# A change to a kernel

A Trainium2 kernel in Tile. Each change is traced through the code before it is run; then its result is given, and at the end why.

## The inputs

From the reference program:

~~~python
D_MODEL = 1024
BATCH = 1
SEQ = 1024
DEPTH = 2
DEC_BATCH = 1
DEC_SEQ = 32
PAST_LEN = 256
CHUNK = 64
N_A_LAYERS = DEPTH // 2
N_B_LAYERS = DEPTH - N_A_LAYERS
A_EXPAND = 128
A_HEADS = D_MODEL // A_EXPAND
A_DK = A_EXPAND
A_DV = D_MODEL // A_HEADS
B_HEAD_DIM = 64
B_Q_HEADS = D_MODEL // B_HEAD_DIM
B_KV_HEADS = 4
B_GROUP = B_Q_HEADS // B_KV_HEADS
WINDOW = 128
WIN_CHUNKS = WINDOW // CHUNK
D_FF = -(-8 * D_MODEL // (3 * 256)) * 256
ROPE_THETA = 10000.0
NORM_EPS = 1e-6
kernel_name = "hgrn2_yoco_swa_sink_stream_step"
F32 = jnp.float32
_drawn_inputs = setup_inputs
def setup_inputs(seed: int = 0) -> dict:
    key = jax.random.key(seed)
    ks = jax.random.split(key, 24)
    nrm = jax.random.normal
    D = D_MODEL
    QW = B_Q_HEADS * B_HEAD_DIM
    KVW = B_KV_HEADS * B_HEAD_DIM
    return {
        "x_prompt": nrm(ks[0], (BATCH, SEQ, D), F32),
        "x_sample": nrm(ks[1], (DEC_BATCH, DEC_SEQ, D), F32),
        "state_hgrn": 0.5 * nrm(ks[2], (N_A_LAYERS, DEC_BATCH, A_HEADS, A_DK, A_DV), F32),
        "cache_k": nrm(ks[3], (DEC_BATCH, WINDOW, B_KV_HEADS, B_HEAD_DIM), F32),
        "cache_v": nrm(ks[4], (DEC_BATCH, WINDOW, B_KV_HEADS, B_HEAD_DIM), F32),
        "norm_mix_pre": 1.0 + 0.05 * nrm(ks[5], (DEPTH, D), F32),
        "norm_mix_post": 1.0 + 0.05 * nrm(ks[6], (DEPTH, D), F32),
        "norm_ffn_pre": 1.0 + 0.05 * nrm(ks[7], (DEPTH, D), F32),
        "norm_ffn_post": 1.0 + 0.05 * nrm(ks[8], (DEPTH, D), F32),
        "w_ffn_in": nrm(ks[9], (DEPTH, D, 2 * D_FF), F32) * D ** -0.5,
        "w_ffn_out": nrm(ks[10], (DEPTH, D_FF, D), F32) * D_FF ** -0.5,
        "w_a_in": nrm(ks[11], (N_A_LAYERS, D, 4 * D), F32) * D ** -0.5,
        "a_lower_bound": 0.1 * nrm(ks[12], (DEPTH, D), F32),
        "a_out_norm": 1.0 + 0.05 * nrm(ks[13], (N_A_LAYERS, A_HEADS, A_DV), F32),
        "w_a_out": nrm(ks[14], (N_A_LAYERS, D, D), F32) * D ** -0.5,
        "kv_norm": 1.0 + 0.05 * nrm(ks[15], (D,), F32),
        "w_kv": nrm(ks[16], (D, 2 * KVW), F32) * D ** -0.5,
        "w_b_q": nrm(ks[17], (N_B_LAYERS, D, QW), F32) * D ** -0.5,
        "b_sinks": 0.5 * nrm(ks[18], (N_B_LAYERS, B_Q_HEADS), F32),
        "w_b_out": nrm(ks[19], (N_B_LAYERS, QW, D), F32) * QW ** -0.5,
    }
def setup_inputs(seed=0):
    import zlib
    import numpy as np
    out = dict(_drawn_inputs(seed))
    spreads = {}
    factors = {'b_sinks': 8.0}
    for name, (base, spread) in spreads.items():
        noise = np.random.default_rng([zlib.crc32(name.encode()), seed]).standard_normal(out[name].shape)
        drawn = base * np.exp(spread * noise) if base else spread * noise
        out[name] = __import__('jax').numpy.asarray(drawn.astype(out[name].dtype))
    for name, factor in factors.items():
        out[name] = (out[name] * factor).astype(out[name].dtype)
    return out
~~~

## The kernel

This version passes the check below. Parts that the changes do not touch are left out, as marked.

~~~python
import numpy as np
from contextlib import ExitStack, nullcontext
import concourse.bass as bass
import concourse.bacc as bacc
import concourse.tile as tile
from concourse import bass_utils, mybir
F32 = mybir.dt.float32
F32R = mybir.dt.float32r
BF16 = mybir.dt.bfloat16
I32 = mybir.dt.int32
U8 = mybir.dt.uint8
AF = mybir.ActivationFunctionType
ALU = mybir.AluOpType
AX = mybir.AxisListType
PSUM = bass.MemoryType.PSUM
D = 1024
KT = 8
NP = 1024
NS = 32
NT = NP + NS
BL = [(0, 384), (384, 384), (768, 288)]
NB = 3
EPS = 1e-6
NF = 22
FBLK = [2, 4, 4, 4, 4, 4]
# ... lines 26 to 46 left out
    assert o == 704
    return m
def build(nc, tc, I, O, dbg=None):
    ctx = ExitStack()
    dbg = dbg or {}
    mult, add, sub, mn = ALU.mult, ALU.add, ALU.subtract, ALU.min
# ... lines 53 to 59 stand in the diff
        return p, p.__enter__()
    def close(p):
        p.__exit__(None, None, None)
    def tt(tag, bufs):
        return tp.tile([128, 384], F32, tag=tag, name=tag, bufs=bufs)
    def mmps():
        return pm.tile([128, 512], F32, tag="mm", name="mm")
    def tmp(bufs=4):
        return tp.tile([128, 384], F32, tag="tmp", name="tmp", bufs=bufs)
    ident = cp.tile([128, 128], F32, name="ident")
    nc.sync.dma_start(ident, I["ident"])
    pv = cp.tile([128, 96], F32, name="pv")
    nc.sync.dma_start(pv, I["pv"])
# ... lines 73 to 77 left out
    def wunit(src, scale=None, lo=None):
        st = wp.tile([128, 1024], F32, tag="wst", name="wst", bufs=2)
        nc.sync.dma_start(st, src)
        wh = wp.tile([128, 1024], F32R, tag="wh", name="wh", bufs=4)
# ... lines 82 to 90 left out
    def wpair(arr, i, scale=None, lo=None):
        return [wunit(arr[2 * i + k], None if scale is None else (scale, 4 * k), lo) for k in range(2)]
    last_mm = [None]
    def mm_fm(ps, W, units, col, ah, al, nk=4, width=256, k_off=0):
        n = len(units) * nk * 3
        i = 0
        for u, (wh, wl) in enumerate(units):
            for k in range(nk):
                c = k * width + col
                h, l = wh[:, c:c + 128], wl[:, c:c + 128]
                a, b = ah(k_off + u * nk + k), al(k_off + u * nk + k)
                for (w, x) in ((h, a), (h, b), (l, a)):
                    last_mm[0] = nc.tensor.matmul(ps[:, :W], w, x, start=i == 0, stop=i == n - 1)
                    i += 1
    def mm_tm(ps, rows, units, xh, xl, t0):
        n = 24
        i = 0
        for u, (wh, wl) in enumerate(units):
            for k in range(4):
                h, l = wh[:, k * 256:k * 256 + 256], wl[:, k * 256:k * 256 + 256]
                kt = u * 4 + k
                a, b = xh[:, kt, t0:t0 + rows], xl[:, kt, t0:t0 + rows]
                for (x, w) in ((a, h), (b, h), (a, l)):
                    last_mm[0] = nc.tensor.matmul(ps[:rows, :256], x, w, start=i == 0, stop=i == n - 1)
                    i += 1
    def after_dense():
        return nullcontext() if last_mm[0] is None else tc.issue_after(last_mm[0].ins)
    def newton(dst, ss, n, cnt, wtag):
        v = tp.tile([128, n], F32, tag=wtag + "v", name="nv", bufs=2)
        t = tp.tile([128, n], F32, tag=wtag + "t", name="nt", bufs=2)
        nc.vector.tensor_scalar(v, ss, 1.0 / cnt, EPS, mult, add)
        nc.vector.tensor_scalar(dst.bitcast(I32), v.bitcast(I32), -0.5, float(0x5f3759df), mult, add)
        nc.vector.tensor_scalar(v, v, -0.5, None, mult)
        for _ in range(3):
            nc.vector.tensor_tensor(t, dst, dst, mult)
            nc.vector.tensor_tensor(t, t, v, mult)
            nc.vector.scalar_tensor_tensor(dst, t, 1.5, dst, add, mult)
    def newacc(b):
        acc = tt("acc", 2)
        if BL[b][1] < 384:
            nc.gpsimd.memset(acc[:, BL[b][1]:], 1.0)
        return acc
    def sq_acc(acc, W, src, first):
        if first:
            nc.scalar.activation(acc[:, :W], src, AF.Square)
        else:
            q = tmp()
            nc.scalar.activation(q[:, :W], src, AF.Square)
            nc.gpsimd.tensor_tensor(acc[:, :W], acc[:, :W], q[:, :W], add)
    def rstd(acc, r):
        ps = mmps()
        with after_dense():
            for j in range(3):
                nc.tensor.matmul(ps[:, j:j + 1], acc[:, j * 128:(j + 1) * 128], ones[:, 0:1], start=True, stop=True)
        newton(r, ps[:, 0:3], 3, D, "n3")
    def rbcast(dst, r, W):
        dm = tt("dm", 1).rearrange("p (a b) -> p a b", a=3)
        nc.vector.tensor_tensor(dm, ident.unsqueeze(1).broadcast_to([128, 3, 128]),
                                r.unsqueeze(2).broadcast_to([128, 3, 128]), mult)
        ps = mmps()
        with after_dense():
            nc.tensor.matmul(ps[:, :W], ones, dm.rearrange("p a b -> p (a b)")[:, :W], start=True, stop=True)
        nc.scalar.copy(dst[:, :W], ps[:, :W])
    def newx(b):
        W = BL[b][1]
        xh = xp.tile([128, KT, W], F32R, tag=f"xh{b}", name=f"xh{b}")
        xl = xp.tile([128, KT, W], F32R, tag=f"xl{b}", name=f"xl{b}")
        return xh, xl
    def put_x(b, k, src, xs, wname):
        W = BL[b][1]
        xh, xl = xs
        if wname is None:
            nc.scalar.copy(xh[:, k, :], src)
            nc.vector.tensor_tensor(xl[:, k, :], src, xh[:, k, :].bitcast(F32), sub)
        else:
            nc.scalar.activation(xh[:, k, :], src, AF.Copy, scale=pcol(wname, k))
            nc.vector.scalar_tensor_tensor(xl[:, k, :], src, pcol(wname, k), xh[:, k, :].bitcast(F32), mult, sub)
    def prenorm(b, acc):
        W = BL[b][1]
        r = cp.tile([128, 3], F32, tag=f"rt{b}", name=f"rt{b}")
        rstd(acc, r)
# ... lines 172 to 174 left out
    def postnorm(b, mix, acc, w2, xold, wnext, spill, yout, done):
        W = BL[b][1]
        r2 = tp.tile([128, 3], F32, tag="r2", name="r2", bufs=2)
        rstd(acc, r2)
        yield
        rb2 = tt("rb2", 1)
        rbcast(rb2, r2, W)
        yield
        if yout is None:
            xs = newx(b)
            nacc = newacc(b)
        dst = spill if yout is None else yout
        for k in range(KT):
            xo = tt("xo", 3)
            nc.sync.dma_start(xo[:, :W], xold[:, k, :])
            t = tmp()
            nc.vector.scalar_tensor_tensor(t[:, :W], mix(k), pcol(w2, k), rb2[:, :W], mult, mult)
            nc.vector.tensor_tensor(xo[:, :W], t[:, :W], xo[:, :W], add)
            if yout is None:
                put_x(b, k, xo[:, :W], xs, wnext)
                sq_acc(nacc, W, xo[:, :W], k == 0)
            nc.sync.dma_start(dst[:, k, :], xo[:, :W])
        if yout is None:
            done(xs, None, None)
            yield
            r = cp.tile([128, 3], F32, tag=f"rt{b}", name=f"rt{b}")
            rstd(nacc, r)
            yield
            rb = cp.tile([128, W], F32, tag=f"rb{b}", name=f"rb{b}")
            rbcast(rb, r, W)
            done(xs, r, rb)
    def ffn(L, nx, post, wmix, w2, xold, wnext, spill, yout, res):
# ... lines 207 to 209 left out
        def fin_mm(j, b):
            if j not in wu:
                wu[j] = wpair(I[f"wfi{L}"], j)
# ... lines 213 to 215 left out
            xh, xl = nx[b][0]
            pa, pb = mmps(), mmps()
# ... lines 218 to 220 left out
        def fin_ev(j, b, pa, pb):
            c0, W = BL[b]
# ... lines 223 to 240 left out
        ps = fin_mm(0, 2)
        for _ in post:
# ... lines 243 to 247 left out
        mix = mp.tile([128, KT, NT], F32, tag="mix", name="mix")
        lu = {}
        def fout(fi, blocks, accs=None, units=None):
            f = FBLK[fi]
            w = 1024 // f
            base = sum(FBLK[:fi])
            for u in units or range(f):
                if accs is None or u not in lu:
                    lu[u] = wunit(I[f"wfo{L}"][base + u])
                unit = lu[u]
                for m in range(w // 128):
                    k = u * (w // 128) + m
                    for b in blocks:
                        c0, W = BL[b]
                        ps = mmps()
                        mm_fm(ps, W, [unit], m * 128, lambda q: gs[base + q][0][:, c0:c0 + W],
                              lambda q: gs[base + q][1][:, c0:c0 + W], nk=f, width=w)
                        dst = mix[:, k, c0:c0 + W]
                        if fi == 0:
                            nc.scalar.copy(dst, ps[:, :W])
                        else:
                            nc.vector.tensor_tensor(dst, dst, ps[:, :W], add)
                        if accs is not None:
                            if k == 0:
                                accs[b] = newacc(b)
                            sq_acc(accs[b], W, dst, k == 0)
        j = 2
        for fi in range(1, len(FBLK)):
            lu.clear()
            for q in range(FBLK[fi]):
                for b in range(NB):
                    fin(j, b)
                if q == 0:
                    fout(fi - 1, range(NB))
                j += 1
        accs = {}
        lu.clear()
        last = len(FBLK) - 1
        def tail(b):
            c0, W = BL[b]
            def done(*r):
                res[b] = r
# ... lines 290 to 319 stand in the diff
    xin = [I[f"x{b}"] for b in range(NB)]
    V, KE = nc.vector, nc.gpsimd
    xs, rts, rbs = [None] * NB, [None] * NB, [None] * NB
    lb = cp.tile([128, 8], F32, name="lb")
    oml = cp.tile([128, 8], F32, name="oml")
# ... lines 325 to 328 left out
    V.tensor_tensor(mx, l0, l1, ALU.max)
    V.tensor_tensor(e0, l0, mx, sub)
    V.tensor_tensor(e1, l1, mx, sub)
    nc.scalar.activation(e0, e0, AF.Exp)
    nc.scalar.activation(e1, e1, AF.Exp)
    V.tensor_tensor(e1, e0, e1, add)
    V.reciprocal(e1, e1)
    V.tensor_tensor(lb, e0, e1, mult)
    V.tensor_scalar(oml, lb, -1.0, 1.0, mult, add)
# ... lines 338 to 360 stand in the diff
            return hp.tile([128, 384], F32, tag=tag, name=tag, bufs=bufs)
        def xload(b, mid=None):
            W = BL[b][1]
            xs[b] = newx(b)
            acc = newacc(b)
            for k in range(KT):
                if k == 4 and mid is not None:
                    mid()
                xo = tt("xo", 3)
                nc.sync.dma_start(xo[:, :W], xin[b][:, k, :])
                put_x(b, k, xo[:, :W], xs[b], "mix_pre0")
                sq_acc(acc, W, xo[:, :W], k == 0)
            yield
            r = rts[b] = cp.tile([128, 3], F32, tag=f"rt{b}", name=f"rt{b}")
            rstd(acc, r)
            yield
            rb = rbs[b] = cp.tile([128, W], F32, tag=f"rb{b}", name=f"rb{b}")
            rbcast(rb, r, W)
        first_units = [wunit(I["wfq"][0])]
        xl0 = xload(0, lambda: first_units.append(wunit(I["wfq"][1])))
        next(xl0)
        msk = hp.tile([128, 704], U8, name="msk")
        for c in (0, 352):
            mf = tmp()
            nc.sync.dma_start(mf[:, :352], I["msk"][:, c:c + 352])
            nc.vector.tensor_copy(msk[:, c:c + 352], mf[:, :352])
        NAT = 6
        atp = [hp.tile([128, 128], F32, name=f"atp{i}") for i in range(NAT)]
        ats = hp.tile([32, 32], F32, name="ats")
        for t in atp + [ats]:
# ... lines 391 to 393 left out
        state = [hp.tile([128, 128], F32, name=f"state{h}") for h in range(8)]
        def vproj(p, b):
            units = wpair(I["wi"], p, lo=None)
            W = BL[b][1]
            vt = vts[p, b] = hp.tile([128, 3, 256], F32, tag="vt", name="vt", bufs=2)
            for jl in range(3):
                rows = min(128, W - jl * 128)
                ps = mmps()
                mm_tm(ps, rows, units, xs[b][0], xs[b][1], jl * 128)
                nc.scalar.activation(vt[:rows, jl, :], ps[:rows, :256], AF.Copy, scale=rts[b][:rows, jl:jl + 1])
        def gproj(p, b):
            units = wpair(I["wg"], p, lo=None)
            W = BL[b][1]
            ro = hp.tile([128, 6], F32, tag="ro", name="ro", bufs=2)
            newton(ro, ssq[p, b], 6, 128, "n6")
            for jl in range(3):
                rows = min(128, W - jl * 128)
                ps = mmps()
                mm_tm(ps, rows, units, xs[b][0], xs[b][1], jl * 128)
                sg = hp.tile([128, 256], F32, tag="sg", name="sg", bufs=2)
                rc = rts[b][:rows, jl:jl + 1]
                nc.scalar.activation(sg[:rows], ps[:rows, :256], AF.Sigmoid, scale=rc)
                V.scalar_tensor_tensor(sg[:rows], ps[:rows, :256], rc, sg[:rows], mult, mult)
                for i in range(2):
                    o = o_raw[2 * p + i, b][:rows, jl, :]
                    V.scalar_tensor_tensor(o, sg[:rows, i * 128:i * 128 + 128], ro[:rows, 3 * i + jl:3 * i + jl + 1],
                                           o, mult, mult)
        def stage_a(h, b):
            W = BL[b][1]
            Wp = 384 if W == 384 else 320
            units = first_units if h == b == 0 else wpair(I["wfq"], h, lo=None)
            xh, xl = xs[b]
# ... lines 426 to 446 left out
            t2 = tmp()
# ... lines 448 to 452 left out
        def stage_b(c):
# ... lines 454 to 462 left out
            c["D64"] = D64 = hp.tile([128, 6], F32, tag="D64", name="D64", bufs=2)
# ... lines 464 to 514 left out
        def masked(at, rows, n4, n16, n64, p1, p2, p3):
# ... lines 516 to 518 left out
            for (o0, x0, x1) in ((0, 0, 4), (1, 4, 7), (2, 7, 9), (3, 9, 10)):
                V.copy_predicated(a[:, :, o0:4], m[:, :, x0:x1], d[:, :, x0:x1])
            a = at.rearrange("p (g i) -> p g i", i=16)
            m = msk[:rows, 320:320 + n16 * 24].rearrange("p (g x) -> p g x", x=24)
            d = p2.rearrange("p (g x) -> p g x", x=24)
            for (o0, x0, x1) in ((4, 0, 12), (8, 12, 20), (12, 20, 24)):
                V.copy_predicated(a[:, :, o0:16], m[:, :, x0:x1], d[:, :, x0:x1])
            if n64 == 0:
                V.copy_predicated(at[:, 16:32], msk[:rows, 512:528], p3)
                return
            a = at.rearrange("p (g i) -> p g i", i=64)
            m = msk[:rows, 512:512 + n64 * 96].rearrange("p (g x) -> p g x", x=96)
            d = p3.rearrange("p (g x) -> p g x", x=96)
            for (o0, x0, x1) in ((16, 0, 48), (32, 48, 80), (48, 80, 96)):
                V.copy_predicated(a[:, :, o0:64], m[:, :, x0:x1], d[:, :, x0:x1])
        def stage_c(c):
            b = c["b"]
            Kt, XX, YY, ZZ, K4, K16, K64, Q64 = (c[n] for n in ("K", "XX", "YY", "ZZ", "K4", "K16", "K64", "Q64"))
# ... lines 537 to 544 stand in the diff
                nc.tensor.matmul(pa[:, 320:512], K4[:, cs], YY[:, 8 * q:8 * q + 8, 4:28], start=True, stop=True)
                nc.tensor.matmul(pb[:, 0:192], K16[:, cs], ZZ[:, 2 * q:2 * q + 2, 16:112], start=True, stop=True)
                nc.tensor.matmul(pb[0:64, 192:256], K64[:, q * 128:q * 128 + 64],
                                 Q64[:, q * 128 + 64:q * 128 + 128], start=True, stop=True)
                at = atp[at_i[0] % NAT]
                at_i[0] += 1
                masked(at, 128, 32, 8, 2, pa[:, 0:320], pa[:, 320:512], pb[:, 0:192])
# ... lines 552 to 558 stand in the diff
                nc.tensor.matmul(pa[:32, 400:416], K16[:, 256:288], ZZ[:, 4, 16:32], start=True, stop=True)
                masked(ats, 32, 8, 2, 0, pa[:32, 0:80], pa[:32, 320:368], pa[:32, 400:416])
            c["D128"] = D128 = hp.tile([128, 3], F32, tag="D128", name="D128", bufs=2)
            Qh = Q64[:, :n * 128].rearrange("p (c t i) -> p c t i", t=2, i=64)
            Kh = K64[:, :n * 128].rearrange("p (c t i) -> p c t i", t=2, i=64)
            Dh = c["D64"][:, :2 * n].rearrange("p (c t) -> p c t", t=2)
            V.tensor_tensor(Qh[:, :, 1], Qh[:, :, 1], Dh[:, :, 0:1].broadcast_to([128, n, 64]), mult)
            KE.tensor_tensor(Kh[:, :, 0], Kh[:, :, 0], Dh[:, :, 1:2].broadcast_to([128, n, 64]), mult)
            KE.tensor_tensor(D128[:, :n], Dh[:, :, 0], Dh[:, :, 1], mult)
        def stage_d(c):
            h, b, n = c["h"], c["b"], c["n"]
            hc = (h % 2) * 128
            vt = vts[h // 2, b]
            Q64, K64 = c["Q64"], c["K64"]
            oraw = o_raw[h, b] = hp.tile([128, 3, 128], F32, tag="oraw", name="oraw", bufs=9)
            if h % 2 == 0:
                ssq[h // 2, b] = hp.tile([128, 6], F32, tag="ssq", name="ssq", bufs=2)
# ... lines 576 to 630 stand in the diff
            for p in range(4):
                fill[2 * p].append(lambda p=p, b=b: vproj(p, b))
# ... lines 633 to 667 stand in the diff
    res = [None] * NB
    f0 = ffn(0, nx, post, mbc, "ffn_post0", xs0d, None, xs1d, None, res)
    next(f0)
    apc, ap = pool("ap")
    kbs, kds, vts, cosin = [None] * NB, [None] * NB, [None] * 9, [None] * NB
    xs, rts, rbs = [None] * NB, [None] * NB, [None] * NB
    def take(b):
        xs[b], rts[b], rbs[b] = res[b]
    def split_v(vf, rows, vt):
        vv = vf[:rows].rearrange("p (g d) -> p g d", g=4)
# ... lines 678 to 690 stand in the diff
        nc.vector.tensor_tensor(t2[:, :W], pA[:, :W], sinr[:, :W], mult)
        nc.vector.tensor_tensor(t1[:, :W], pB[:, :W], sinr[:, :W], mult)
# ... lines 693 to 709 stand in the diff
        kb = kbs[b] = ap.tile([128, 4, 512], F32, tag="kb", name="kb", bufs=2)
        for du in range(2):
            rs = slice(du * 64, du * 64 + 64)
            if b > 0:
                nc.sync.dma_start(kb[rs, :, 0:128], kds[b - 1].rearrange("g hf r t -> (hf r) g t")[:, :, 256:384])
            nc.sync.dma_start(kb[rs, :, 128:128 + W], kd.rearrange("g hf r t -> (hf r) g t"))
        if b == 2:
            nc.sync.dma_start(O["kp"], a[:, :, 128:256])
            nc.sync.dma_start(O["ks"][:, :, 96:128], a[:, :, 256:288])
    def vproj1(b):
        W = BL[b][1]
        xh, xl = xs[b]
        units = wpair(I["wv"], 0, scale="kv", lo=None)
        for jl in range(3):
# ... lines 724 to 729 stand in the diff
            if j == 7:
                nc.sync.dma_start(O["vp"], vf)
# ... lines 732 to 742 stand in the diff
    nx = [None] * NB
    with tc.tile_pool(name="aps", bufs=1, space=PSUM, reuse_waits="tile") as aps:
        nsink = ap2.tile([128, 16], F32, name="nsink")
        nc.sync.dma_start(nsink, I["sinks"])
        nc.vector.tensor_scalar(nsink, nsink, -1.0, None, mult)
        mkf = tmp()
        nc.sync.dma_start(mkf, I["mk"])
# ... lines 750 to 752 left out
        nc.sync.dma_start(kc, I["ckd"])
        vcf = tmp()[:, :256]
        nc.sync.dma_start(vcf, I["cv"])
        vc = split_v(vcf, 128, ap2.tile([128, 4, 128], F32R, name="vc"))
        nc.sync.dma_start(O["ks"][:, :, 0:96], I["ckf"][:, :, 32:128])
        nc.sync.dma_start(O["vs"][0:96, :], I["cv"][32:128, :])
# ... lines 759 to 765 stand in the diff
            qt = ap2.tile([128, 2, W], F32, tag="qt", name="qt", bufs=4)
            nc.sync.dma_start(qt, qd.rearrange("pi pr hf r t -> (pr hf r) pi t"))
            qts[b, g] = qt
        def att_s(b, g, jl):
            j = 3 * b + jl
            samp = j == 8
            rows = 32 if samp else 128
            qs = slice(jl * 128, jl * 128 + rows)
            kb = kbs[b]
            if samp:
                keys = [(kc, 0, 128), (kb, 384, 32)]
                vals = [(vc, 128), (vts[8], 32)]
                lo, kend = 0, 160
            elif j == 0:
                keys, vals, lo, kend = [(kb, 128, 128)], [(vts[0], 128)], 128, 256
            else:
                keys, vals, lo, kend = [(kb, jl * 128, 256)], [(vts[j - 1], 128), (vts[j], 128)], 0, 256
            rm = ap2.tile([128, 4], F32, tag="rm", name="rm", bufs=2)
            pss = []
            for pr in range(2):
                ps = aps.tile([128, 512], F32, tag="sc", name="sc", bufs=2)
# ... lines 787 to 802 left out
                pss.append(pvw)
# ... lines 804 to 810 left out
            for hh in (0, 2, 1, 3):
                nc.scalar.activation(P[:rows, hh, lo:kend], pss[hh % 2][:rows, hh // 2, lo:kend], AF.Exp,
                                     bias=ng[:rows, hh:hh + 1], scale=0.125, accum_out=rs[:rows, hh:hh + 1])
            nc.scalar.activation(es[:rows], es[:rows], AF.Exp)
            nc.vector.tensor_tensor(rs[:rows], rs[:rows], es[:rows], add)
            nc.vector.reciprocal(rs[:rows], rs[:rows])
            for hh in range(4):
                nc.vector.tensor_scalar(P[:rows, hh, lo:kend], P[:rows, hh, lo:kend], rs[:rows, hh:hh + 1], None, mult)
            return dict(b=b, g=g, rows=rows, qs=qs, vals=vals, lo=lo, P=P)
        def att_t(c):
            rows, P = c["rows"], c["P"]
            N = 4 * rows
# ... lines 823 to 829 stand in the diff
                off += n
                pth = ap2.tile([128, 512], F32R, tag="pth", name="pth", bufs=2)
                ptl = ap2.tile([128, 512], F32R, tag="ptl", name="ptl", bufs=2)
                nc.scalar.copy(pth[:n, :N], ptp[:n, :N])
                nc.vector.tensor_tensor(ptl[:n, :N], ptp[:n, :N], pth[:n, :N].bitcast(F32), sub)
                c["pt"].append((pth, ptl))
        def att_v(c):
            rows, g, qs, vals = c["rows"], c["g"], c["qs"], c["vals"]
            N = 4 * rows
            oh, ol = os[c["b"]]
            pav = aps.tile([128, 512], F32, tag="pav", name="pav", bufs=1)
            for i, ((vt, n), (pth, ptl)) in enumerate(zip(vals, c["pt"])):
                nc.tensor.matmul(pav[:, :N], vt[:n, g, :], pth[:n, :N], start=i == 0, stop=False)
                nc.tensor.matmul(pav[:, :N], vt[:n, g, :], ptl[:n, :N], start=False, stop=i == len(vals) - 1)
            pw = pav[:, :N].rearrange("p (pi pr q) -> p pi pr q", pi=2, pr=2)
            ot = tmp()[:, :256].rearrange("p (a q) -> p a q", a=2)
            nc.scalar.copy(ot[0:64, :, :rows], pw[64:128, :, 0, :])
            nc.scalar.copy(ot[64:128, :, :rows], pw[0:64, :, 1, :])
            nc.vector.tensor_tensor(ot[0:64, :, :rows], ot[0:64, :, :rows], pw[0:64, :, 0, :], add)
            nc.vector.tensor_tensor(ot[64:128, :, :rows], ot[64:128, :, :rows], pw[64:128, :, 1, :], add)
# ... lines 850 to 891 stand in the diff
    ctx.close()
def _units(w, groups):
    k, _ = w.shape
    out = []
    for cols in groups:
        sub = w[:, cols].reshape(k // 512, 4, 128, 256)
        out.append(sub.transpose(0, 2, 1, 3).reshape(k // 512, 128, 1024))
    return np.ascontiguousarray(np.concatenate(out, 0))
def _fout_units(w):
    out = []
    k = 0
    for f in FBLK:
        width = 1024 // f
        blk = w[k * 128:(k + f) * 128].reshape(f, 128, f, width)
        out.append(blk.transpose(2, 1, 0, 3).reshape(f, 128, 1024))
        k += f
    return np.ascontiguousarray(np.concatenate(out, 0))
def pack(inp):
# ... lines 910 to 912 left out
    A = {f"x{b}": np.ascontiguousarray(xt[:, :, c0:c0 + W]) for b, (c0, W) in enumerate(BL)}
# ... lines 914 to 955 left out
    A["cos"] = np.ascontiguousarray(np.tile(np.cos(ang).astype(np.float32), (4, 1)))
    A["sin"] = np.ascontiguousarray(np.tile(np.sin(ang).astype(np.float32), (4, 1)))
    return A
OUTS = {**{f"y{b}": (128, KT, W) for b, (_, W) in enumerate(BL)},
# ... lines 960 to 968 left out
def kernel(**inputs):
    A = pack(inputs)
    nc = bacc.Bacc("TRN2", target_bir_lowering=False, num_devices=1)
    I = {k: nc.dram_tensor("in_" + k, v.shape, mybir.dt.from_np(v.dtype), kind="ExternalInput").ap()
         for k, v in A.items()}
    O = {k: nc.dram_tensor("out_" + k, s, F32, kind="ExternalOutput").ap() for k, s in OUTS.items()}
# ... lines 975 to 978 left out
~~~

## The check

Each version is built for the chip and then run in the instruction-level simulator with its race detector on. The run must end, and the outputs must be finite and agree with the reference within bounds. A version can fail by a data race, a semaphore race, a deadlock, NaN or inf, wrong values, a read of memory that it has not written, or a refusal by the build. The simulator fills memory that was never written with NaN and refuses most reads of bytes that still belong to an earlier tile. Tile gives a tile its slot at its first write; tiles of one tag take their slots in the order in which the code first writes them, while other ready work may be reordered; a deadlock over slots is found when the kernel is built.

## Change 1, to the kernel above

~~~diff
--- before.py
+++ after.py
@@ -53,7 +53,7 @@
     cp = ctx.enter_context(tc.tile_pool(name="cp", bufs=1))
     xp = ctx.enter_context(tc.tile_pool(name="xp", bufs=1))
     tp = ctx.enter_context(tc.tile_pool(name="tp", bufs=1))
-    pm = ctx.enter_context(tc.tile_pool(name="pm", bufs=3, space=PSUM))
+    pm = ctx.enter_context(tc.tile_pool(name="pm", bufs=4, space=PSUM))
     wp = ctx.enter_context(tc.tile_pool(name="wp", bufs=1))
     def pool(name, side="left"):
         p = tc.tile_pool(name=name, bufs=1, reuse_waits="tile", side=side)
@@ -290,30 +290,31 @@
             return postnorm(b, lambda k: mix[:, k, c0:c0 + W], accs[b], w2, xold[b], wnext,
                             None if spill is None else spill[b], None if yout is None else yout[b], done)
         fout(last, [0], accs)
-        fout(last, [1], accs, [0, 1])
-        t0 = tail(0)
-        next(t0)
-        fout(last, [1], accs, [2, 3])
-        next(t0)
-        next(t0, None)
-        fout(last, [2], accs, [0, 1])
-        t1 = tail(1)
-        next(t1)
-        fout(last, [2], accs, [2, 3])
-        next(t1)
-        next(t1, None)
-        for _ in t0:
-            pass
+        ts = {}
+        def step(b):
+            if b not in ts:
+                ts[b] = tail(b)
+            next(ts[b], None)
+        for b in (1, 2):
+            fout(last, [b], accs, [0])
+            step(b - 1)
+            fout(last, [b], accs, [1, 2])
+            step(b - 1)
+            step(b - 1)
+            fout(last, [b], accs, [3])
         close(gpc)
+        if yout is None:
+            yield
+        step(2)
         yield
-        t2 = tail(2)
-        next(t2)
-        yield
-        for _ in t2:
-            pass
-        for _ in t1:
-            pass
+        step(2)
+        step(2)
         close(mpc)
+        for b in (0, 1, 2):
+            yield
+            step(b)
+            yield
+            step(b)
     xs0d = [tc.dram_tile([128, KT, W], F32, name=f"xsa{b}") for b, (_, W) in enumerate(BL)]
     xs1d = [tc.dram_tile([128, KT, W], F32, name=f"xsb{b}") for b, (_, W) in enumerate(BL)]
     xs2d = [tc.dram_tile([128, KT, W], F32, name=f"xsc{b}") for b, (_, W) in enumerate(BL)]
@@ -338,23 +339,25 @@
     mbc, mb = pool("mb0", "right")
     omix, os = {}, [None] * NB
     nx = [None] * NB
-    def opiece(b, cg, arr, pre, w2, xold, wnext, spill):
+    def outproj(b, arr, pre, w2, xold, wnext, spill):
         W = BL[b][1]
         oh, ol = os[b]
-        if cg == 0:
-            omix[b] = (mb.tile([128, KT, 384], F32, tag="mixb", name="mixb", bufs=1), newacc(b))
-        mix, acc = omix[b]
-        units = wpair(arr, cg, scale=pre, lo=None)
-        for m in range(2):
+        mix = mb.tile([128, KT, 384], F32, tag="mixb", name="mixb", bufs=1)
+        acc = newacc(b)
+        for k in range(KT):
+            if k % 2 == 0:
+                units = wpair(arr, k // 2, scale=pre)
             ps = mmps()
-            mm_fm(ps, W, units, m * 128, lambda k: oh[:, k, :], lambda k: ol[:, k, :])
-            k = cg * 2 + m
+            mm_fm(ps, W, units, (k % 2) * 128, lambda q: oh[:, q, :], lambda q: ol[:, q, :])
             nc.scalar.copy(mix[:, k, :W], ps[:, :W])
             sq_acc(acc, W, mix[:, k, :W], k == 0)
-        if cg == 3:
-            def done(*r):
-                nx[b] = r
-            return postnorm(b, lambda k: mix[:, k, :W], acc, w2, xold[b], wnext, spill[b], None, done)
+            yield
+        def done(*r):
+            nx[b] = r
+        yield from postnorm(b, lambda k: mix[:, k, :W], acc, w2, xold[b], wnext, spill[b], None, done)
+    def go(g, n=1):
+        for _ in range(n):
+            next(g, None)
     with tc.tile_pool(name="hp", bufs=1) as hp, \
             tc.tile_pool(name="hps", bufs=1, space=PSUM) as hps:
         def ht(tag, bufs=2):
@@ -537,8 +540,8 @@
             c["n"] = n = 3 if b < 2 else 2
             c["AT"] = []
             for q in range(n):
-                pa = hps.tile([128, 512], F32, tag="psA", name="psA", bufs=2)
-                pb = hps.tile([128, 512], F32, tag="psB", name="psB", bufs=1)
+                pa = hps.tile([128, 512], F32, tag="hsc", name="psA", bufs=2)
+                pb = hps.tile([128, 512], F32, tag="hsc", name="psB", bufs=2)
                 cs = slice(q * 128, q * 128 + 128)
                 nc.tensor.matmul(pa[:, 0:320], Kt[:, cs], XX[:, 32 * q:32 * q + 32, :].rearrange("p a b -> p (a b)"),
                                  start=True, stop=True)
@@ -552,7 +555,7 @@
                 nc.scalar.copy(at[0:64, 64:128], pb[0:64, 192:256])
                 c["AT"].append(at)
             if b == 2:
-                pa = hps.tile([128, 512], F32, tag="psA", name="psA", bufs=2)
+                pa = hps.tile([128, 512], F32, tag="hsc", name="psA", bufs=2)
                 nc.tensor.matmul(pa[:32, 0:80], Kt[:, 256:288], XX[:, 64:72, :].rearrange("p a b -> p (a b)"),
                                  start=True, stop=True)
                 nc.tensor.matmul(pa[:32, 320:368], K4[:, 256:288], YY[:, 16:18, 4:28], start=True, stop=True)
@@ -576,55 +579,60 @@
                 if b == 2:
                     nc.gpsimd.memset(ssq[h // 2, b], 1.0)
             sso = ssq[h // 2, b][:, 3 * (h % 2):3 * (h % 2) + 3]
-            S = state[h]
-            for q in range(n + (1 if b == 2 else 0)):
-                samp = q == n
-                rows = 32 if samp else 128
+            chunks = [(q, 128, at, c["D128"][:, q:q + 1]) for q, at in enumerate(c["AT"])]
+            if b == 2:
+                chunks.append((2, 32, ats, c["D64"][:, 4:5]))
+                S0 = hp.tile([128, 128], F32, tag="S", name="S", bufs=1)
+                nc.sync.dma_start(S0, I["state"][h])
+            pt = hps.tile([128, 512], F32, tag="hs", name="pt", bufs=1)
+            kT = hp.tile([128, 3, 128], F32, tag="kT", name="kT", bufs=1)
+            po = hps.tile([128, 512], F32, tag="po", name="po", bufs=1)
+            for (q, rows, _, _) in chunks:
+                nc.tensor.transpose(pt[:rows, q * 128:q * 128 + 128], K64[:, q * 128:q * 128 + rows], ident)
+            kTf = kT.rearrange("p a b -> p (a b)")
+            nc.scalar.copy(kTf[:, :n * 128], pt[:, :n * 128])
+            if b == 2:
+                nc.scalar.copy(kTf[:32, 256:384], pt[:32, 256:384])
+            for (q, rows, at, _) in chunks:
+                nc.tensor.matmul(po[:rows, q * 128:q * 128 + 128], at[:rows, :rows], vt[:rows, q, hc:hc + 128],
+                                 start=q == 0, stop=False, skip_group_check=True)
+            for (q, rows, _, dcol) in chunks:
                 j = 3 * b + q
-                ccs = slice(q * 128, q * 128 + rows)
-                at = ats if samp else c["AT"][q]
-                if samp:
-                    S = hp.tile([128, 128], F32, tag="S", name="S", bufs=1)
-                    nc.sync.dma_start(S, I["state"][h])
-                dcol = c["D64"][:, 4:5] if samp else c["D128"][:, q:q + 1]
-                v = vt[:rows, q, hc:hc + 128]
-                pt = hps.tile([128, 512], F32, tag="hs", name="pt", bufs=2)
-                nc.tensor.transpose(pt[:rows, :128], K64[:, ccs], ident)
-                kT = hp.tile([128, 128], F32, tag="kT", name="kT", bufs=2)
-                nc.scalar.copy(kT[:rows], pt[:rows, :128])
-                po = hps.tile([128, 512], F32, tag="hs", name="po", bufs=2)
-                first = j == 0
-                nc.tensor.matmul(po[:rows, :128], at[:rows, :rows], v, start=True, stop=first)
-                if not first:
-                    nc.tensor.matmul(po[:rows, :128], Q64[:, ccs], S, start=False, stop=True)
-                pu = hps.tile([128, 512], F32, tag="hs", name="pu", bufs=2)
-                nc.tensor.matmul(pu[:, :128], kT[:rows], v, start=True, stop=True)
-                nc.scalar.copy(oraw[:rows, q, :], po[:rows, :128])
+                S = S0 if j == 8 else state[h]
+                pu = hps.tile([128, 512], F32, tag="hs", name="pu", bufs=1)
+                nc.tensor.matmul(pu[:, :128], kT[:rows, q], vt[:rows, q, hc:hc + 128], start=True, stop=True)
+                if j == 0:
+                    nc.scalar.copy(S, pu[:, :128])
+                    continue
+                nc.tensor.matmul(po[:rows, q * 128:q * 128 + 128], Q64[:, q * 128:q * 128 + rows], S, start=False,
+                                 stop=True, skip_group_check=True)
+                V.scalar_tensor_tensor(S, S, dcol, pu[:, :128], mult, add)
+                if j == 7:
+                    nc.sync.dma_start(O["st_p"][h], S)
+                if j == 8:
+                    nc.sync.dma_start(O["st_s"][h], S)
+            of = oraw.rearrange("p a b -> p (a b)")
+            nc.scalar.copy(of[:, :n * 128], po[:, :n * 128])
+            if b == 2:
+                nc.scalar.copy(of[:32, 256:384], po[:32, 256:384])
+            for (q, rows, _, _) in chunks:
                 jk = hp.tile([128, 128], F32, tag="jk", name="jk", bufs=1)
                 nc.scalar.activation(jk[:rows], oraw[:rows, q, :], AF.Square, accum_out=sso[:rows, q:q + 1])
-                if first:
-                    nc.scalar.copy(S, pu[:, :128])
-                else:
-                    V.scalar_tensor_tensor(S, S, dcol, pu[:, :128], mult, add)
-                if j == 7:
-                    nc.sync.dma_start(O["st_p"][h], S)
-                if samp:
-                    nc.sync.dma_start(O["st_s"][h], S)
         def oback(b):
             W = BL[b][1]
             oh, ol = os[b] = newx(b)
             for h in range(8):
-                pt = hps.tile([128, 512], F32, tag="psA", name="pgt", bufs=2)
+                pt = hps.tile([128, 512], F32, tag="hsc", name="pgt", bufs=2)
                 for jl in range(3):
                     rows = min(128, W - jl * 128)
                     nc.tensor.transpose(pt[:, jl * 128:jl * 128 + rows], o_raw[h, b][:rows, jl, :],
                                         ident[:rows, :rows])
                 nc.scalar.copy(oh[:, h, :], pt[:, :W])
                 V.tensor_tensor(ol[:, h, :], pt[:, :W], oh[:, h, :].bitcast(F32), sub)
-        def op0(b, cg):
-            return opiece(b, cg, I["wao"], "a_out", "mix_post0", xin, "ffn_pre0", xs0d)
+        def op0(b):
+            return outproj(b, I["wao"], "a_out", "mix_post0", xin, "ffn_pre0", xs0d)
+        OP = [op0(b) for b in range(NB)]
         p1 = p2 = None
-        post = None
         xld = None
         for b in range(NB):
             fill = {h: [] for h in range(8)}
@@ -633,35 +641,45 @@
                 if p < 3:
                     fill[2 * p + 3].append(lambda p=p, b=b: gproj(p, b))
             if b > 0:
-                fill[1].append(lambda b=b: (gproj(3, b - 1), oback(b - 1)) and None)
-                for cg in range(4):
-                    fill[(2, 3, 4, 6)[cg]].append(lambda cg=cg, b=b: op0(b - 1, cg))
+                fill[1].append(lambda b=b: (gproj(3, b - 1), oback(b - 1)))
+                o = OP[b - 1]
+                for h in (2, 3, 4):
+                    fill[h].append(lambda o=o: go(o, 2))
+                if b == 1:
+                    fill[6].append(lambda o=o: go(o, 2))
+            if b == 2:
+                for h, n in ((0, 1), (1, 2), (4, 1), (5, 1)):
+                    fill[h].insert(0, lambda n=n: go(OP[0], n))
             for h in range(8):
                 c = stage_a(h, b)
                 if p2 is not None:
                     stage_d(p2)
                 for f in fill[h]:
-                    post = f() or post
+                    f()
                 if p1 is not None:
                     stage_c(p1)
                 stage_b(c)
                 p2, p1 = p1, c
-                if post is not None and (h == 7 or b > 1 or h < 4):
-                    next(post, None)
                 if xld is not None:
-                    next(xld, None)
+                    go(xld)
                 if b + 1 < NB and h == 3:
                     xld = xload(b + 1)
-                    next(xld)
+                    go(xld)
+        o = OP[1]
         stage_d(p2)
+        go(o)
         stage_c(p1)
-        for _ in post:
-            pass
+        go(o)
         stage_d(p1)
+        go(o)
         gproj(3, 2)
+        go(o, 2)
         oback(2)
-    for cg in range(4):
-        post = op0(2, cg)
+    post = OP[2]
+    for i in range(8):
+        go(post)
+        if i in (3, 7):
+            go(OP[1])
     def run(g):
         for _ in g or ():
             pass
@@ -678,13 +696,22 @@
         nc.scalar.copy(vt[:rows, :, 0:64], vv)
         nc.vector.tensor_tensor(vt[:rows, :, 64:128], vv, vt[:rows, :, 0:64].bitcast(F32), sub)
         return vt
-    def rope(b, units):
+    def rope(b, units, res):
         W = BL[b][1]
         xh, xl = xs[b]
+        pA = mmps()
+        mm_fm(pA, W, units, 0, lambda k: xh[:, k, :], lambda k: xl[:, k, :])
+        yield
+        pB = mmps()
+        mm_fm(pB, W, units, 128, lambda k: xh[:, k, :], lambda k: xl[:, k, :])
+        if cosin[b] is None:
+            yield
+            c0 = BL[b][0]
+            cosin[b] = [ap.tile([128, 384], F32, tag=t, name=t, bufs=1) for t in ("cosr", "sinr")]
+            for t, n in zip(cosin[b], ("cos", "sin")):
+                nc.sync.dma_start(t[:, :W], I[n][:, c0:c0 + W])
+                nc.gpsimd.tensor_tensor(t[:, :W], t[:, :W], rbs[b][:, :W], mult)
         cosr, sinr = cosin[b]
-        pA, pB = mmps(), mmps()
-        mm_fm(pA, W, units, 0, lambda k: xh[:, k, :], lambda k: xl[:, k, :])
-        mm_fm(pB, W, units, 128, lambda k: xh[:, k, :], lambda k: xl[:, k, :])
         a = ap.tile([128, 2, 384], F32, tag="ra", name="ra", bufs=1)
         t1, t2 = tmp(), tmp()
         nc.vector.tensor_tensor(a[:, 0, :W], pA[:, :W], cosr[:, :W], mult)
@@ -693,17 +720,12 @@
         nc.vector.tensor_tensor(a[:, 1, :W], pB[:, :W], cosr[:, :W], mult)
         nc.gpsimd.tensor_tensor(a[:, 0, :W], a[:, 0, :W], t1[:, :W], sub)
         nc.gpsimd.tensor_tensor(a[:, 1, :W], a[:, 1, :W], t2[:, :W], add)
-        return a
+        res.append(a)
     def kproj(b):
         c0, W = BL[b]
-        cosr = ap.tile([128, 384], F32, tag="cosr", name="cosr", bufs=1)
-        sinr = ap.tile([128, 384], F32, tag="sinr", name="sinr", bufs=1)
-        cosin[b] = (cosr, sinr)
-        nc.sync.dma_start(cosr[:, :W], I["cos"][:, c0:c0 + W])
-        nc.sync.dma_start(sinr[:, :W], I["sin"][:, c0:c0 + W])
-        nc.gpsimd.tensor_tensor(cosr[:, :W], cosr[:, :W], rbs[b][:, :W], mult)
-        nc.gpsimd.tensor_tensor(sinr[:, :W], sinr[:, :W], rbs[b][:, :W], mult)
-        a = rope(b, wpair(I["wk"], 0, scale="kv", lo=None))
+        r = []
+        yield from rope(b, wpair(I["wk"], 0, scale="kv", lo=None), r)
+        a = r[0]
         kd = kds[b] = tc.dram_tile([4, 2, 32, W], F32, name=f"kd{b}")
         for hf in range(2):
             nc.sync.dma_start(kd[:, hf], a[:, hf, :W])
@@ -724,6 +746,7 @@
             rows = min(128, W - jl * 128)
             ps = mmps()
             mm_tm(ps, rows, units, xh, xl, jl * 128)
+            yield
             vf = tmp()[:, :256]
             nc.scalar.activation(vf[:rows], ps[:rows, :256], AF.Copy, scale=rts[b][:rows, jl:jl + 1])
             j = 3 * b + jl
@@ -732,11 +755,20 @@
             if j == 8:
                 nc.sync.dma_start(O["vs"][96:128, :], vf[:32])
             vts[j] = split_v(vf, rows, ap.tile([128, 4, 128], F32R, tag="vt", name="vt", bufs=6))
+            if jl < 2:
+                yield
     take(0)
-    kproj(0)
-    next(f0)
-    vproj1(0)
-    next(f0, None)
+    gk, gv = kproj(0), vproj1(0)
+    go(gk)
+    go(f0)
+    go(gk)
+    go(f0)
+    go(f0)
+    go(gv)
+    go(f0)
+    take(0)
+    go(gk)
+    go(gv)
     ap2c, ap2 = pool("ap2")
     mbc, mb = pool("mb1", "right")
     omix, os = {}, [None] * NB
@@ -759,7 +791,9 @@
         qts = {}
         def qproj(b, g):
             W = BL[b][1]
-            a = rope(b, wpair(I["wq"], g, scale="mix_pre1", lo=None))
+            r = []
+            yield from rope(b, wpair(I["wq"], g, scale="mix_pre1", lo=None), r)
+            a = r[0]
             qd = tc.dram_tile([2, 2, 2, 32, W], F32, name=f"qd{b}_{g}")
             for hf in range(2):
                 nc.sync.dma_start(qd[:, :, hf].rearrange("pi pr r t -> (pi pr) r t"), a[:, hf, :W])
@@ -823,7 +857,7 @@
             off = c["lo"]
             c["pt"] = []
             for (vt, n) in c["vals"]:
-                ptp = aps.tile([128, 512], F32, tag="ptp", name="ptp", bufs=2)
+                ptp = aps.tile([128, 512], F32, tag="ptp", name="ptp", bufs=1)
                 for hh in range(4):
                     nc.tensor.transpose(ptp[:n, hh * rows:hh * rows + rows], P[:rows, hh, off:off + n],
                                         ident[:rows, :rows])
@@ -850,42 +884,52 @@
             nc.scalar.copy(oh[:, 2 * g:2 * g + 2, qs], ot[:, :, :rows])
             nc.vector.tensor_tensor(ol[:, 2 * g:2 * g + 2, qs], ot[:, :, :rows],
                                     oh[:, 2 * g:2 * g + 2, qs].bitcast(F32), sub)
-        def op1(b, cg):
-            return opiece(b, cg, I["wbo"], None, "mix_post1", xs1d, "ffn_pre1", xs2d)
+        def op1(b):
+            return outproj(b, I["wbo"], None, "mix_post1", xs1d, "ffn_pre1", xs2d)
+        go(gv, 4)
+        gq = [qproj(0, g) for g in range(4)]
         for g in range(4):
-            qproj(0, g)
-        post = None
+            go(gq[g])
+            if g < 2:
+                go(f0)
+            go(gq[g])
+            if g < 2:
+                go(f0)
+        go(f0)
+        K, Vp, Q = {}, {}, {}
+        for b in (1, 2):
+            take(b)
+            K[b], Vp[b] = kproj(b), vproj1(b)
+            Q[b] = [qproj(b, g) for g in range(4)]
+        OP = [op1(b) for b in range(NB)]
+        plan = {0: {}, 1: {}, 2: {}}
+        k, v, q = K[1], Vp[1], Q[1]
+        plan[0] = {0: [(k, 1)], 1: [(k, 2)], 2: [(v, 2)], 3: [(v, 2)], 4: [(v, 2)], 5: [(q[0], 1)], 6: [(q[0], 1)],
+                   7: [(q[1], 1)], 8: [(q[1], 1)], 9: [(q[2], 1)], 10: [(q[2], 1)], 11: [(q[3], 1)], 12: [(q[3], 1)]}
+        k, v, q, o = K[2], Vp[2], Q[2], OP[0]
+        plan[1] = {0: [(k, 1), (k, 2)], 1: [(o, 1)], 2: [(v, 4)], 3: [(v, 2), (o, 1)], 4: [(q[0], 1), (o, 1)],
+                   5: [(q[0], 1), (o, 1)], 6: [(o, 1)], 7: [(q[1], 1), (o, 1)], 8: [(q[1], 1), (o, 1)],
+                   9: [(q[2], 1), (o, 1)], 10: [(q[2], 1)], 11: [(o, 1), (q[3], 1)], 12: [(q[3], 1)]}
+        p, o = OP[0], OP[1]
+        plan[2] = {0: [(p, 2)], 1: [(o, 1)], 2: [(o, 1)], 3: [(o, 1)], 4: [(p, 1)], 5: [(o, 1), (p, 1)], 6: [(o, 1)],
+                   7: [(o, 1)], 8: [(o, 1)], 9: [(o, 1)], 10: [], 11: [(o, 1)], 12: [(o, 2)]}
         for b in range(NB):
             os[b] = newx(b)
-            fill = []
-            if b + 1 < NB:
-                take(b + 1)
-                fill += [(0, lambda: kproj(b + 1)), (1, lambda: vproj1(b + 1))]
-                fill += [(3 * g + 3, lambda g=g: qproj(b + 1, g)) for g in range(4)]
-            if b > 0:
-                fill += [((1, 4, 6, 7)[cg], lambda cg=cg: op1(b - 1, cg)) for cg in range(4)]
-            fill.sort(key=lambda f: f[0])
             prev = None
-            for u in range(12):
-                g, jl = u // 3, u % 3
-                c = att_s(b, g, jl)
+            for u in range(13):
                 if prev is not None:
                     att_t(prev)
-                while fill and fill[0][0] <= u:
-                    post = fill.pop(0)[1]() or post
+                c = att_s(b, u // 3, u % 3) if u < 12 else None
+                for f, n in plan[b][u]:
+                    go(f, n)
                 if prev is not None:
                     att_v(prev)
                 prev = c
-                if post is not None and u > 7:
-                    next(post, None)
-            att_t(prev)
-            while fill:
-                post = fill.pop(0)[1]() or post
-            att_v(prev)
-            for _ in post or ():
-                pass
-        for cg in range(4):
-            post = op1(2, cg)
+        post = OP[2]
+        for i in range(8):
+            go(post)
+            if i in (3, 7):
+                go(OP[1])
     close(ap2c)
     close(apc)
     run(ffn(1, nx, post, mbc, "ffn_post1", xs2d, None, None, [O[f"y{b}"] for b in range(NB)], [None] * NB))
~~~

### Trace

1. Hunks in order.
- `pm` bufs 3 to 4: tag `mm`, one more PSUM bank.
- `ffn` tail: `step(b)` drives `tail(b)`, with new yields. `close(mpc)` now precedes the last `rstd` and `rbcast`.
- `opiece` becomes the generator `outproj`: tags `mixb`, `acc`, `mm`.
- `stage_c`: `psA` (2) and `psB` (1) merge into `hsc` (2).
- `stage_d`: `hs` bufs 1 (`pt`, `pu`), new `po` bufs 1, `kT` [128,3,128] bufs 1.
- `oback` uses `hsc`. `OP` generators are stepped from `fill`.
- `rope`, `kproj`, `vproj1`, `qproj` become generators. `cosr`/`sinr` are created inside `rope`.
- `ptp` bufs 2 to 1. The attention loop is driven by `plan`.

2. PSUM banks. First phase: mm 4 + hsc 2 + hs 1 + po 1 = 8. Attention: mm 4 + sc 2 + pav 1 + ptp 1 = 8. Both equal the eight banks.

3. `stage_d` accumulation. Do three groups in `po` clobber each other? The Trainium skill, "PSUM — Partial Sum Buffer", states that the first-matmul flag clears written-bits over the bank for the quadrants written. Groups on disjoint columns work when only the first matmul carries the flag.
- `start=q == 0` sets it once, with 128 rows.
- q=1 and q=2 find clear bits and overwrite. The `Q64` matmuls then add.
- For b=2, `chunks` is q=0, 1 and (2, 32 rows). Columns 256:384 use quadrant 0, cleared by q=0.
- At j=0 no add is made, as before.

The sums are right if the build accepts `skip_group_check`, whose handling is not printed.

4. `hs` with one slot. `pt` is read by the `kT` copies, written before the first `pu`. Each `pu` is read by the copy or `scalar_tensor_tensor` before the next `pu`. The `Q64 @ S` matmul precedes the update of `S` in code. `kT` has three separate [128,128] slices and costs the SBUF pool 512 B more per partition. `hsc`: `pa` and `pb` hold both slots, and `masked` plus the `pb` copy read them before the next q. `ptp`: the copy and subtract follow each tile at once. No cycle arises here.

5. `outproj` step numbers: 1–8 are k=0..7. Step 9 is `rstd(acc)`, step 10 `rbcast`, step 11 the loop (`newx`, `nacc`), step 12 `rstd(nacc)`, step 13 the final `rbcast`.
- OP[0]: steps 1–8 at b=1, h=2,3,4,6. At b=2, h0 runs 9, h1 runs 10–11, h4 runs 12, h5 runs 13.
- Step 11 is inserted before `oback(1)`. `newx(0)` replaces `os[0]`, whose readers ended at step 8.
- OP[1]: steps 1–6 at b=2, 7–11 after the loop, 12–13 inside the `post` loop.
- `mixb` (1): OP[1] writes it at h2, after step 11 of OP[0]. OP[2] writes it after step 11 of OP[1].

6. Tag `acc`, 2 slots, first phase.
- b=1: the OP[0] acc is live from h2. The `xload(2)` acc opens at h3 and is read at h4.
- b=2: the OP[0] acc is read at h0. nacc0 lives h1 to h4 beside the OP[1] acc, which opens at h2.
- nacc1 then sits beside the OP[2] acc until i=3.

At most two are live, so the tag holds.

7. `ffn` tail, same tag. accs0 and accs1 are live, and `step(0)` reads accs0. nacc0 opens at t0 step 3 and is not read until the final loop. For b=2:
- `fout(last, [2], accs, [0])` has k=0 and runs `accs[2] = newacc(2)`.
- Live at that point: accs1, read only by the following `step(1)`; nacc0, read only after `close(mpc)`; accs2. That makes three tiles for two slots.

In the passing code `next(t0, None)` ran t0 only to step 3. The order there was `next(t0)` (rstd), `next(t0)` (rbcast), then the loop creating nacc0. `fout(last, [2], accs, [0, 1])` followed with accs1 unread, so three tiles overlapped in code order there too.

8. Resolving that overlap. accs2 waits for accs1's release, which needs `rstd(accs1)`. `rstd` is under `after_dense()`, an issue edge behind the last dense matmul, and needs an `mm` slot. accs1 is complete only if `fout(last, [1], accs, [3])` ran, and it did, before b=2.
- `FBLK[5]`=4 gives w=256, two `ps` per unit. They are released by `tensor_tensor(dst, dst, ps, add)`, which does not need `acc`.
- `sq_acc` for k=1 takes `tmp` and blocks on accs2 until `rstd(accs1)`, holding one of 4 slots.

So `rstd(accs1)` can run and accs2 gets its slot. This overlap resolves.

9. Next allocation. `step(1)` twice more: t1 step 3 opens nacc1. Live now are nacc0 and accs2, so nacc1 needs one released. accs2 is released by `step(2)`, and that needs `fout(last, [2], accs, [3])`, written after t1's loop. The old code had the same three, with `fout [2,3]` written before the loop. In the new order the t1 loop runs first:
- k=0 `sq_acc` writes nacc1 and blocks.
- k=1..7 each take `q = tmp()`, read by a gpsimd add into nacc1, which blocks.
- Each k also takes `t = tmp()`. Tag order: t0, t1, q1, t2, q2, t3, q3, t4, q4. q1..q4 hold all four slots, so t5 cannot be written.
- `xo` (3 slots): xo0 is read by the blocked Square into nacc1 and stays held.

10. Does anything free a slot? `fout(last, [2], accs, [3])` calls `sq_acc(accs[2], ...)` for k=6,7, each with `q = tmp()`. These `tmp` tiles come later in the tag's write order than t5..q7, which wait on q1..q4, which wait on nacc1. accs2 therefore never completes, and `rstd(accs2)` never frees its slot.

The other candidate is nacc0, freed by `rstd(nacc0)` at t0 step 4. It needs `newton` tiles `n3v`/`n3t` and `mm` slots written in code order after those of `step(2)`'s `rstd(accs2)`. Tile keeps the write order within tag `mm`, so this `ps` follows the `ps` of `rstd(accs2)`, which is blocked on accs2. Both exits are closed: nacc1 → accs2 → `tmp` → nacc1.

11. Remaining places, briefly.
- `take(0)` first yields `rbs[0]` None, but `cosin` is built at the third `go(gk)`. f0 calls before it: `next`, then three `go(f0)` reach `close(mpc)`, and the fourth runs t0 step 4 only. Counting again: `next` stops at the yield after `close(gpc)`; go 1 runs `step(2)`; go 2 runs two steps and stops at the loop's first yield; go 3 runs rstd; go 4 runs `rbcast`. `take(0)` then holds `rb`.
- `vproj1` reads `rts` after its yield, after that `take`.
- Five later `go(f0)` calls finish b=1 and b=2 before `take`.

12. Weighing. Banks fit. The slot cycle of steps 9–10 follows from tag write order on every schedule and is met at build time, in the first `ffn`. The forecast is a deadlock reported by the build.

Verdict before the run: it deadlocks (chance of passing: 10 in 100).

### Result

The version deadlocked.

~~~text
DeadlockException: Deadlock detected!
Tile acc_15714 (needed by I-15722, InstActivation from kernel.py::135) is waiting for a slot of tag 'acc' (without tag= or offset=, a tile's tag is its name) of pool 'tp' (bufs=2); all of that tag's slots are held by acc_15464, acc_15599.
Tile cosr_16731 (needed by I-16733, InstDMACopy from kernel.py::712) is waiting for a slot of tag 'cosr' (without tag= or offset=, a tile's tag is its name) of pool 'ap' (bufs=1); all of that tag's slots are held by cosr_16095.
Tile sinr_16732 (needed by I-16735, InstDMACopy from kernel.py::712) is waiting for a slot of tag 'sinr' (without tag= or offset=, a tile's tag is its name) of pool 'ap' (bufs=1); all of that tag's slots are held by sinr_16096.
Tile wh_16208 (needed by I-16214, InstTensorCopy from kernel.py::88) is waiting for a slot of tag 'wh' (without tag= or offset=, a tile's tag is its name) of pool 'wp' (bufs=4); all of that tag's slots are held by wh_15841, wh_15851, wh_16046, wh_16056.
Tile wst_16315 (needed by I-16316, InstDMACopy from kernel.py::80) is waiting for a slot of tag 'wst' (without tag= or offset=, a tile's tag is its name) of pool 'wp' (bufs=2); all of that tag's slots are held by wst_16206, wst_16216.
Tile tmp_15770 (needed by I-15771, InstTensorScalarPtr from kernel.py::191) is waiting for a slot of tag 'tmp' (without tag= or offset=, a tile's tag is its name) of pool 'tp' (bufs=4); all of that tag's slots are held by tmp_15731, tmp_15742, tmp_15753, tmp_15764.
Tile xo_15790 (needed by I-15791, InstDMACopy from kernel.py::189) is waiting for a slot of tag 'xo' (without tag= or offset=, a tile's tag is its name) of pool 'tp' (bufs=3); all of that tag's slots are held by xo_15715, xo_15768, xo_15779.
If the tiles on a line above must be live at the same time, raise bufs= for their tag or give some of them another tag.
  line 1019, in kernel: with tile.TileContext(nc) as tc:
~~~

## Trying a fix

Step 9 found it: `acc_15714` is block 1's `nacc`, while `acc_15464` (block 0's `nacc`) and `acc_15599` (`accs[2]`) fill `bufs=2`. The four `tmp` and three `xo` holders follow. Block 0's `rstd(nacc, r)` can be made to precede it; a third slot would cost 1536 bytes per partition.

~~~diff
--- before.py
+++ after.py
@@ -300,4 +300,6 @@
             step(b - 1)
             fout(last, [b], accs, [1, 2])
+            if b == 2:
+                step(0)
             step(b - 1)
             step(b - 1)
~~~

The fourth step of block 0 reads its `nacc` before block 1 opens one, so only `accs[2]` and the new tile remain. The old `rt0` should have no reader left. The final loop then runs `rbcast` for block 0 one resume earlier, still before the second `take(0)`; its extra step does nothing, as in the second `ffn`. No space is added. The risk is a fault that the deadlock hid, such as the unclosed groups in `po`; passing is likely. Chance of passing: 82 in 100.

The patched version passed the check.

The run confirms that reading block 0's `nacc` before block 1 opens its own cures the deadlock, and that the unclosed groups in `po` pass this check; the patched version was not run on a chip. Two slots still suffice. Block 0's second `rstd` moves from the third `go(f0)` into the opening `next(f0)`, three resumes earlier, so it no longer sits between the second phase's projections. Its `rbcast` comes one resume earlier, and one later `step(0)` does nothing. The rest of the change stays.

## Why change 1 failed

By the rule that the check states, tiles of one tag are first written in code order, so a tile may wait for a release written later only if that release needs no tile queued behind the blocked work. In the passing kernel block 1's `nacc` also waited for a later release, in `for _ in t0`. But `fout(last, [2], accs, [2, 3])` stood before t1's loop, and block 0's `rstd(nacc, r)` could free a slot without needing `tmp`. The change wrote unit 3 of block 2 after t1's loop, and block 0's `rstd(nacc, r)` after `rstd(accs[2])`, so both releases stood behind the wait.

On a chip. The build stops while the instructions are being ordered, so no program exists and nothing reaches a chip.

The trace in hindsight. The forecast was right, by the real cause. Steps 9 and 10 decided it: the held `tmp` and `xo` slots match the message. Step 11's first count, "the fourth runs t0 step 4 only", is false for the failing version: go 3 runs `rstd` and go 4 `rbcast`, as its recount says. Step 3 rested on the unprinted handling of `skip_group_check`; the patched version keeps those matmuls, so the build accepts them, and the chip is not run. Step 8 gave accs2 a slot, which fits the message's two holders.

To carry over. When a change reorders the first writes or the last uses of pooled tiles, count the live tiles of each tag at each allocation. Where a tile must wait, check whether every release that could serve it needs a tile, of any tag, that is queued behind the blocked work.
